# A change to a kernel

A Trainium2 kernel in raw Bass. Each change is traced through the code before it is run; then its result is given, and at the end why.

## The inputs

From the reference program:

~~~python
D_MODEL = 1024
BATCH = 1
SEQ = 512
DEPTH = 1
GRID_W = 64
CTX_LEN = 256
DA_HEADS = 4
DA_HEAD_DIM = 64
DA_V_DIM = 2 * DA_HEAD_DIM
DA_WIDTH = DA_HEADS * DA_V_DIM
HG_HEADS = 4
HG_HEAD_DIM = 128
HG_WIDTH = HG_HEADS * HG_HEAD_DIM
MIX_WIDTH = DA_WIDTH + HG_WIDTH
IN_WIDTH = 3 * DA_WIDTH + 5 * HG_WIDTH
SPLITS = (DA_WIDTH, 2 * DA_WIDTH, 3 * DA_WIDTH, 3 * DA_WIDTH + HG_WIDTH,
          3 * DA_WIDTH + 2 * HG_WIDTH, 3 * DA_WIDTH + 3 * HG_WIDTH, 3 * DA_WIDTH + 4 * HG_WIDTH)
CTX_KV_END = 3 * DA_WIDTH + 3 * HG_WIDTH
CTX_SPLITS = (DA_WIDTH, 2 * DA_WIDTH, 2 * DA_WIDTH + HG_WIDTH, 2 * DA_WIDTH + 2 * HG_WIDTH)
CHUNK = 64
Q_BLOCK = 128
N_EXPERTS = 16
CAPACITY_FACTOR = 2
EXPERT_FF = 1024
ROPE_THETA = 10000.0
NORM_EPS = 1e-6
N_MIXERS = 3
N_LAYERS_A = len(range(0, DEPTH, N_MIXERS))
N_LAYERS_B = len(range(1, DEPTH, N_MIXERS))
N_LAYERS_C = len(range(2, DEPTH, N_MIXERS))
RMS_EPS = 1e-6
D_FF = 4 * D_MODEL
CONV_W = 4
GDN_DK = 128
GDN_DV = 128
def setup_inputs(seed=0):
    out = dict(first_inputs(seed))
    for name, value in second_inputs(seed + 1).items():
        if name != "x":
            out[name + "_2"] = value
    return out
def setup_inputs(seed=0):
    import zlib
    import numpy as np
    out = dict(_drawn_inputs(seed))
    spreads = {}
    factors = {'norm_post_ffn': 3.047,
     'norm_mix_g_2': 3.326,
     'norm_mlp_g_2': 11.962,
     'gdn_o_norm_g_2': 18.12,
     'final_norm_g_2': 7.689}
    for name, (base, spread) in spreads.items():
        noise = np.random.default_rng([zlib.crc32(name.encode()), seed]).standard_normal(out[name].shape)
        drawn = base * np.exp(spread * noise) if base else spread * noise
        out[name] = jnp.asarray(drawn.astype(out[name].dtype))
    for name, factor in factors.items():
        out[name] = (out[name] * factor).astype(out[name].dtype)
    return out
~~~

## The kernel

This version passes the check below. Parts that the changes do not touch are left out, as marked.

~~~python
import math
import numpy as np
import concourse.bass as bass
import concourse.mybir as mybir
F32 = mybir.dt.float32
F32R = mybir.dt.float32r
U8 = mybir.dt.uint8
ALU = mybir.AluOpType
ACT = mybir.ActivationFunctionType
AX = mybir.AxisListType
P = 128
D = 1024
KD = D // P
T = 512
TC = 256
TT = T // P
CT = TC // P
TA = T + TC
AT = TA // P
COLS = 512
GRID_W = 64
HEADS = 4
# ... lines 23 to 26 left out
CAP = 2 * T // EXPERTS
# ... lines 28 to 31 left out
LEVELS = [1, 2, 4, 8, 16, 32, 64]
KB = 1024
V_C, V_CCTX, V_PREMIX, V_PREFFN, V_MIX2, V_MLP2, V_BADA, V_LB = 0, 8, 16, 24, 32, 40, 48, 96
V_ROWS = 112
# ... lines 36 to 40 left out
def shape_constants():
# ... lines 42 to 50 left out
    after = (i[:, None] > i[None, :]).astype(np.float32)
# ... lines 52 to 61 left out
    for L in LEVELS:
        b = i // L
# ... lines 64 to 76 left out
def allocate(nc):
    base = (nc.sbuf_base + 31) // 32 * 32
    def place(name, shape, at, dtype=F32):
        return nc.alloc_sbuf_tensor_at(name, shape, dtype, offset=base + at)
# ... lines 81 to 86 left out
    m.after = m.table[:, 3 * P:4 * P]
# ... lines 88 to 92 left out
    m.masks = place("masks", [P, 2 * len(LEVELS), P], at, U8)
    at += 2 * len(LEVELS) * P
    m.near_masks = place("near_masks", [P, len(LEVELS) - 1, P // 2], at, U8)
    at += (len(LEVELS) - 1) * P // 2
# ... lines 97 to 115 left out
    def arena(name, shape, kb, dtype=F32):
        size = int(np.prod(shape[1:])) * (1 if dtype == U8 else 4)
        assert kb * KB + size <= 122 * KB + 0, name
        return place(name, shape, work + int(kb * KB), dtype)
    def scratch(name, shape, kb, dtype=F32):
        return place(name, shape, kb * KB, dtype)
    def small(name, shape, at, dtype=F32):
        return place(name, shape, gates + at, dtype)
# ... lines 124 to 161 left out
def stream(eng, m, I, first, last, freed=None):
# ... lines 163 to 171 left out
def split_buffers(m, tag, places):
    return [[m.arena(f"{tag}_{n}{b}", [P, KD * P], kb + off, F32R) for n, off in (("hi", 0), ("lo", 4))]
            for b, kb in enumerate(places)]
def shaped(part, by_rows):
    return part[:, :].rearrange("p (k n) -> p k n", n=COLS if by_rows else P)
def product3(pe, out, a, b, start, stop):
    for i, (x, y) in enumerate(((a[0], b[0]), (a[0], b[1]), (a[1], b[0]))):
# ... lines 179 to 187 left out
def modulation(nc, m, I):
    rows = m.arena("vec_rows", [V_ROWS, P], 72)
# ... lines 190 to 217 left out
    with nc.Block() as block:
        @block.sync
        def _(sp):
            spans = [("c", V_C), ("norm_pre_mix", V_PREMIX), ("norm_pre_ffn", V_PREFFN),
                     ("norm_mix_g_2", V_MIX2), ("norm_mlp_g_2", V_MLP2), ("b_ada", V_BADA)]
            for name, at in spans:
                src = I[name].rearrange("o (k p) -> (o k) p", p=P)
                sp.dma_start(rows[at:at + src.shape[0], :], src).then_inc(rows_in, 16)
            sp.dma_start(rows[V_CCTX:V_CCTX + KD, :], I["c_ctx"].rearrange("(k p) -> k p", p=P)).then_inc(rows_in, 16)
            sp.dma_start(rows[V_LB:V_ROWS, :], I["hg_lower_bound"].rearrange("l d (h p) -> (l d h) p", p=P)).then_inc(rows_in, 16)
            sp.dma_start(conv_rows[:, :], I["gdn_conv_w_2"][0].rearrange("j (k p) -> (j k) p", p=P)).then_inc(rows_in, 16)
            sp.dma_start(m.table[:, :], I["k_table"]).then_inc(table_in, 16)
            sp.dma_start(x[:, 0:CT, :], I["ctx"][0].rearrange("(t p) d -> p t d", p=P)).then_inc(x_in[0], 16)
            sp.dma_start(x[:, CT:AT, :], I["x"][0].rearrange("(t p) d -> p t d", p=P)).then_inc(x_in[1], 16)
# ... lines 232 to 242 left out
        def _(pe):
            def turn(k):
# ... lines 245 to 248 left out
                for t in range(AT):
                    if k == 0:
                        pe.wait_ge(xn_ready, t + 1)
                    o = bank[:, b + 1, t * P:(t + 1) * P] if t < CT else bank[:, b, (t - CT) * P:(t - CT + 1) * P]
# ... lines 253 to 256 left out
            pe.transpose(bank[:, 0, 0:V_ROWS], rows[:, :], m.ident[0:V_ROWS, 0:V_ROWS])
# ... lines 258 to 275 left out
        def _(act):
            act.wait_ge(vecs_ready, 1)
            act.activation(sig[:, :], m.vecs[:, V_C:V_C + 16], ACT.Sigmoid).then_inc(sig_ready, 1)
            for t in range(AT):
                act.wait_ge(x_in[0 if t < CT else 1], 16)
# ... lines 281 to 286 left out
            for k in range(KD):
                act.wait_ge(turned, k + 1)
                act.activation(m.hT[:, k, 0:TC], bank[:, 5 + 2 * (k % 2), 0:TC], ACT.Copy).then_inc(ctx_out, 1)
        @block.vector
        def _(dve):
# ... lines 292 to 304 left out
            for k in range(KD):
                dve.wait_ge(turned, k + 1)
                dve.tensor_copy(m.hT[:, k, TC:TA], bank[:, 4 + 2 * (k % 2), :]).then_inc(lat_out, 1)
# ... lines 308 to 311 left out
            bias = m.vecs[:, V_BADA:V_BADA + 16].rearrange("p (g j) -> p g j", j=4).unsqueeze(3).to_broadcast([P, 4, 4, 2])
            link(dve.tensor_tensor(m.mod[:, 0:16, :].rearrange("p (g j) s -> p g j s", j=4), cols, bias, ALU.add))
            g = m.vecs[:, V_PREMIX:V_PREMIX + KD].unsqueeze(2).to_broadcast([P, KD, 2])
            dve.scalar_tensor_tensor(out=m.a1[:, :, :], in0=m.mod[:, 8:16, :], scalar=1.0, in1=g,
                                     op0=ALU.add, op1=ALU.mult)
def project_in(nc, m, I):
    bank = m.bank
    h = (m.arena("hT_hi", [P, KD, TA], 98, F32R), m.scratch("hT_lo", [P, KD, TA], 32, F32R))
# ... lines 320 to 325 left out
    for s, (name, major, ctx) in enumerate((("v", 0, 1), ("qT", 1, 0), ("kT", 1, 1), ("zf", 1, 1), ("zb", 1, 1),
                                            ("hv", 0, 1), ("hqT", 1, 0), ("hg", 0, 0))):
        dst = m.proj[name]
        off = 0 if ctx else TC
# ... lines 330 to 332 left out
        for i in range(4):
            if major:
                made = [len(units) + n for n in range(2 if ctx else 1)]
                units.append((TC, T, dst[:, i, TC - off:TC - off + T]))
                if ctx:
                    units.append((0, TC, dst[:, i, 0:TC]))
# ... lines 339 to 347 left out
    lat, ctx = slice(TC, TA), slice(0, TC)
# ... lines 349 to 360 left out
    full = 2 * len(LEVELS) * P
    wide_masks = m.arena("wide_masks", [P, full + (len(LEVELS) - 1) * P // 2], 32)
# ... lines 363 to 388 left out
    with nc.Block() as block:
        @block.sync
        def _(sp):
            for n, name in enumerate(("q1", "k1", "q2", "k2")):
# ... lines 393 to 396 left out
        def _(pe):
# ... lines 398 to 403 left out
            for q, (s, i, by_rows, made) in enumerate(quarters):
# ... lines 405 to 431 left out
        def _(pool):
# ... lines 433 to 435 left out
            for r, u in enumerate(turns):
# ... lines 437 to 548 left out
def attention(nc, m, I):
# ... lines 550 to 554 left out
    e = m.arena("exp_scores", [P, 2, 2, TA], 92)
    a = m.arena("softmax_diff", [P, 2, TA], 104)
    aT = m.arena("softmax_diff_T", [P, 2, TA], 110)
# ... lines 558 to 571 left out
    def scores(n, i):
        b = 3 * (n % 2)
        return bank[:, b:b + 3, :].rearrange("p a n -> p (a n)")[:, i * TA:(i + 1) * TA]
    pv = bank[:, 7, 2 * P:3 * P]
    with nc.Block() as block:
# ... lines 577 to 580 left out
        def _(pe):
            def turn(w):
# ... lines 583 to 587 left out
                for i, (b, first, count) in enumerate(HALVES):
# ... lines 589 to 591 left out
            def score(n):
# ... lines 593 to 595 left out
                for i, c0 in ((0, 0), (1, 0), (0, TC), (1, TC), (0, 2 * TC), (1, 2 * TC)):
                    c1 = c0 + TC
# ... lines 598 to 624 left out
        def _(act):
# ... lines 626 to 631 left out
            for n in range(N + 2):
                if n < N:
                    exp_of(n, 0)
                    exp_of(n, 1)
                if 1 <= n <= N:
                    w = n - 1
                    for i, (b, first, count) in enumerate(HALVES):
                        act.wait_ge(turned, 2 * w + i + 1)
                        act.activation(aT[:, w % 2, first * P:(first + count) * P], bank[:, b, 0:count * P], ACT.Copy).then_inc(diffT_ready, 1)
                if n % 2 == 0 and n < N:
                    d, h = divmod(n // 2, HEADS)
                    act.activation(m.kl[d][:, h, :], z[d][:, h, :], ACT.Identity, bias=m.ones[:, 0:1], scale=-1.0)
                if n >= 2:
                    w = n - 2
                    h, t = units[w]
                    act.wait_ge(pv_ready, w + 1)
                    act.activation(out[:, t, h * P:(h + 1) * P], pv, ACT.Copy, scale=ri[:, w, 0:1]).then_inc(pv_out, 1)
        @block.vector
        def _(dve):
            def bias_of(n, i):
                dve.wait_ge(scores_ready, n + 1)
                dve.tensor_reduce(mx[:, n, i:i + 1], scores(n, i), AX.X, ALU.max).then_inc(max_ready, 1)
                dve.wait_ge(max_ready, 2 * n + i + 1)
                dve.tensor_scalar(nb[:, n, i:i + 1], mx[:, n, i:i + 1], -SCALE, None, ALU.mult).then_inc(bias_ready, 1)
            def difference(n):
                dve.wait_ge(exp_ready, 2 * n + 2)
                dve.reciprocal(ri[:, n, :], rs[:, n, :]).then_inc(inv_ready, 1)
                dve.wait_ge(inv_ready, 2 * n + 1)
                dve.scalar_tensor_tensor(out=ratio[:, n, 0:1], in0=rs[:, n, 0:1], scalar=ri[:, n, 1:2], in1=m.neg_lam[:, :],
                                         op0=ALU.mult, op1=ALU.mult).then_inc(inv_ready, 1)
                dve.wait_ge(inv_ready, 2 * n + 2)
                if n >= 2:
                    dve.wait_ge(turned, 2 * (n - 1))
                dve.scalar_tensor_tensor(out=a[:, n % 2, :], in0=e[:, n % 2, 1, :], scalar=ratio[:, n, 0:1], in1=e[:, n % 2, 0, :],
                                         op0=ALU.mult, op1=ALU.add).then_inc(diff_ready, 1)
            for i in range(2):
                bias_of(0, i)
            for n in range(N):
                if n + 1 < N:
                    for i in range(2):
                        bias_of(n + 1, i)
                difference(n)
def recurrence(nc, m, I):
    bank, q, hv = m.bank, m.proj["hqT"], m.proj["hv"]
    z = (m.proj["zf"], m.proj["zb"])
    kl, qr, S = m.kl, m.qr, m.states
    nL = len(LEVELS)
    H = HEADS
    B = P // 2
    near = m.arena("h_near", [P, H * TT, B], 28)
    spare = [m.scratch("hg_total0", [P, H * TA // 2], 56), m.arena("hg_total1", [P, H * TA // 2], 112)]
    late = [m.arena(f"hg_late{d}", [P, H * TA // 8], 118 + 1.5 * d) for d in range(2)]
    m.rest_rows = m.arena("ada_rows2", [P, 2, COLS], 112)
    bias = m.small("ada_bias_rows", [P, 2, COLS], 4 * KB)
    norm = m.arena("ada_norm_rows", [P, 2, COLS], 24)
    rest_done = m.sem("rest_done")
    squares = m.arena("da_square", [P, P], 121)
    squared = m.sem("da_squared")
    bias_set, bias_in, bias_added = m.sem("ada_bias_set"), m.sem("ada_bias_in"), m.sem("ada_bias_added")
    kT = [m.arena(f"hkT{d}", [P, AT, COLS], 32 + 12 * d) for d in range(2)]
    sides = ((1, 0), (0, 1))
    orders = ([0, 1, 2, 3, 4], [1, 0, 5, 4, 3])
    turns = [(d, c) for d in range(2) for c in orders[d]]
    gains = [(d, j) for d in range(2) for j in range(len(orders[d]))]
    cross = nL - 1
    gain_bank = (0, 1, 6, 7, 4, 5, 2, 3, 0, 1)
    def total(d, l):
        if l >= 4:
            at = H * TA // 8 - H * TA // 2 ** (l - 1)
            return late[d][:, at:at + H * TA // 2 ** l]
        src = (z[d][:, :, :].rearrange("p h t -> p (h t)"), spare[d], z[d][:, :, :].rearrange("p h t -> p (h t)"), spare[d])[l]
        return src[:, 0:H * TA // LEVELS[l]]
    def halves(t, L):
        return t[:, :, :].rearrange("p h t -> p (h t)").rearrange("p (n two l) -> p n two l", two=2, l=L)
    def lat_halves(t, L):
        return t[:, :, :].rearrange("p h (n two l) -> p h n two l", two=2, l=L)
    def cut(h):
        return slice(h * P, (h + 1) * P)
    def pair(l):
        b = 2 * (l % 3)
        return bank[:, b:b + 2, :].rearrange("p a n -> p (a n)").rearrange("p (u n) -> p u n", n=B)
    diag_bank = bank[:, 6:8, :].rearrange("p a n -> p (a n)").rearrange("p (u n) -> p u n", n=B)
# ... lines 714 to 719 stand in the diff
    state = [m.sem(f"state_ready{d}") for d in range(2)]
    with nc.Block() as block:
        @block.sync
        def _(sp):
            sp.wait_ge(bias_set, 2)
            for g in range(8):
                at = (2 * D + g * COLS)
                q = 32 * (g % 4)
                sp.dma_start(bias[q:q + 1, g // 4, :], I["b_ada"][0:1, at:at + COLS]).then_inc(bias_in, 16)
            for g, name, at in ((0, "norm_post_mix", 0), (1, "norm_post_mix", COLS), (6, "norm_post_ffn", 0), (7, "norm_post_ffn", COLS)):
                q = 32 * (g % 4)
                sp.dma_start(norm[q:q + 1, g // 4, :], I[name][0:1, at:at + COLS]).then_inc(bias_in, 16)
            stream(sp, m, I, S_REST + 2, S_EXP, lambda s: (rest_done, s - S_REST + 1))
            sp.wait_ge(bias_in, 12 * 16)
        @block.gpsimd
# ... lines 735 to 740 stand in the diff
                src = total(d, l).rearrange("p (n two) -> p n two", two=2)
                if l:
# ... lines 743 to 748 stand in the diff
                rows = lat_halves(qr[d], L)[:, :, :, qh, :]
                far = total(d, l).rearrange("p (h n two) -> p h n two", h=H, two=2)[:, :, TC // (2 * L):, kh:kh + 1]
                dve.wait_ge(q_side[d], l + 1)
# ... lines 752 to 762 stand in the diff
                    dve.wait_ge(read_out, l)
                mask = m.near_masks[:, l, :].unsqueeze(1).to_broadcast([P, H * TT, B])
                dve.copy_predicated(near[:, :, :], mask, pair(l)).then_inc(read_out, 1)
            for d in range(2):
                dve.tensor_tensor(qr[d][:, :, :], q[:, :, :], z[d][:, :, TC:TA], ALU.mult).then_inc(q_side[d], 1)
            for l, L in enumerate(LEVELS):
                for d in range(2):
                    grow_total(d, l)
                for d in range(2):
                    dve.wait_ge(product[d], l + 1)
                    if d == 0 and l == 0:
                        dve.wait_ge(diag, 1)
                    if l:
                        dve.wait_ge(total_ready[d], l)
                    grow_key(d, l, L)
                    grow_query(d, l, L)
                if l < cross:
# ... lines 780 to 785 stand in the diff
            for n, (d, j) in enumerate(gains):
                dve.wait_ge(gain, n + 1)
                b = gain_bank[n]
                if j == 0:
                    dve.tensor_copy(S[d][:, 0], bank[:, b, :]).then_inc(state[d], 1)
                    continue
                if j == 1:
                    dve.wait_ge(total_ready[d], nL)
                dve.wait_ge(state[d], j)
                for h in range(H):
                    at = h * AT + orders[d][j]
                    ins = dve.scalar_tensor_tensor(out=S[d][:, j, cut(h)], in0=S[d][:, j - 1, cut(h)], scalar=total(d, nL)[:, at:at + 1],
                                                   in1=bank[:, b, cut(h)], op0=ALU.mult, op1=ALU.add)
                ins.then_inc(state[d], 1)
        @block.tensor
        def _(pe):
            def levels(l, L, d):
                qh, kh = sides[d]
                out = pair(l)
                for h in range(H):
                    for c in range(TT):
                        u = h * TT + c
                        if L < B:
                            for i in range(2):
                                at = c * P + i * B
                                mm = pe.matmul(out[i * B:(i + 1) * B, u, :].rearrange("p (n two l) -> p n two l", two=2, l=L)[:, :, qh, :],
                                               kl[d][:, h, TC + at:TC + at + B],
                                               qr[d][:, h, at:at + B].rearrange("p (n two l) -> p n two l", two=2, l=L)[:, :, qh, :],
                                               start=True, stop=True)
                        else:
                            t, s = c * P + qh * B, c * P + kh * B
                            mm = pe.matmul(out[kh * B:(kh + 1) * B, u, :], kl[d][:, h, TC + s:TC + s + B],
                                           qr[d][:, h, t:t + B], start=True, stop=True)
                mm.then_inc(product[d], 1)
            def diagonal():
                for h in range(H):
                    for c in range(TT):
                        for d in range(2):
                            for i in range(2):
                                at = c * P + i * B
                                mm = pe.matmul(diag_bank[i * B:(i + 1) * B, h * TT + c, :], kl[d][:, h, TC + at:TC + at + B],
                                               q[:, h, at:at + B], start=(d == 0), stop=(d == 1), skip_group_check=True)
                mm.then_inc(diag, 1)
            diagonal()
            for l, L in enumerate(LEVELS):
                for d in range(2):
                    pe.wait_ge(q_side[d], l + 1)
                    if l:
                        pe.wait_ge(k_side[d], l)
                    if l >= 3:
                        pe.wait_ge(read_out, l - 2)
                    levels(l, L, d)
                if l == 0:
                    pe.wait_ge(diag_out, 1)
                for j in ((0, 1), (2,), (3,), (4,), (5,), (6,), (7,))[l]:
# ... lines 841 to 847 stand in the diff
                    pe.wait_ge(kT_ready, g - 3)
                for h in range(H):
                    mm = pe.transpose(bank[:, b, cut(h)], kl[d][:, h, cut(c)], m.ident)
                mm.then_inc(k_turned, 1)
            for n, (d, j) in enumerate(gains):
                pe.wait_ge(kT_ready, min(n + 3, len(turns)))
                if n == 0:
                    pe.wait_ge(cross_out, 2)
                if n == 2:
                    pe.wait_ge(bias_added, 1)
                if n >= 8:
                    pe.wait_ge(state[0], n - 7)
                c = orders[d][j]
                for h in range(H):
                    mm = pe.matmul(bank[:, gain_bank[n], cut(h)], kT[d][:, c, cut(h)], hv[:, c, cut(h)], start=True, stop=True)
                mm.then_inc(gain, 1)
        @block.scalar
        def _(act):
            act.wait_ge(diag, 1)
            act.activation(near[:, :, :], diag_bank, ACT.Copy).then_inc(diag_out, 1)
            for t in range(TT):
                for h in range(HEADS):
                    n = t * HEADS + h
                    if n:
                        act.wait_ge(squared, n)
                    act.activation(squares[:, :], m.mix_da[:, t, h * P:(h + 1) * P], ACT.Square, accum_out=m.da_ss[:, t, h:h + 1]).then_inc(squared, 1)
            for d in range(2):
                qh, kh = sides[d]
                act.wait_ge(product[d], nL)
                act.activation(m.scores[kh * B:(kh + 1) * B, :, :].rearrange("p h (c n) -> p (h c) n", n=P)[:, :, qh * B:(qh + 1) * B],
                               pair(cross)[kh * B:(kh + 1) * B], ACT.Copy).then_inc(cross_out, 1)
            for g, (d, c) in enumerate(turns):
                act.wait_ge(k_turned, g + 1)
                if c == orders[d][0]:
                    act.wait_ge(total_ready[d], 4)
                    act.wait_ge(q_side[d], 4)
                act.activation(kT[d][:, c, :], bank[:, 2 + g % 4, :], ACT.Copy).then_inc(kT_ready, 1)
            act.wait_ge(read_out, cross)
            for i in range(2):
                act.activation(m.scores[i * B:(i + 1) * B, :, :].rearrange("p h (c n) -> p (h c) n", n=P)[:, :, i * B:(i + 1) * B],
                               near[i * B:(i + 1) * B], ACT.Copy)
def mix_outputs(nc, m, I):
    bank, hv, hg, da = m.bank, m.proj["hv"], m.proj["hg"], m.mix_da
    sq = m.scratch("mix_square", [P, 2, COLS], 56)
    o = m.scratch("mix_o", [P, 2, COLS], 60)
    sel = m.cos.rearrange("p (g n) -> p g n", g=4)
    sel_ready, gates_ready, gates_out, cols_ready, quarter_in = [
        m.sem(f"rest_{n}") for n in ("sel_ready", "gates", "gates_out", "cols", "quarter_in")]
    mod_ready = m.sem("rest_mod")
    sd = m.arena("mix_sd", [P, TT + 1, TT * HEADS], 120)
    ss = m.arena("mix_ss", [P, TT, HEADS], 120.5)
    rstd = m.arena("mix_rstd", [P, TT + 1, TT * HEADS], 121)
    o_ready, squared, summed, rooted, inverse, scaled = [
        m.sem(f"mix_{n}") for n in ("o_ready", "squared", "summed", "rooted", "inverse", "scaled")]
    da_rooted, da_inverse = m.sem("mix_da_rooted"), m.sem("mix_da_inverse")
    weights_in = m.sem("mix_weights_in")
    w = m.arena("mix_norm_w", [P, 2], 119.5)
    def heads(v):
        return v.rearrange("p (h v) -> p h v", v=P)
    def wide(v):
        return v.unsqueeze(2).to_broadcast([P, HEADS, P])
    with nc.Block() as block:
        @block.sync
        def _(sp):
            sp.dma_start(w[:, 0:1], I["da_subln"].rearrange("o p -> p o")).then_inc(weights_in, 16)
            sp.dma_start(w[:, 1:2], I["hg_norm"].rearrange("o p -> p o")).then_inc(weights_in, 16)
            sp.dma_start(m.vecs[:, V_PREFFN:V_PREFFN + KD].rearrange("p (r j) -> p r j", r=2),
                         I["norm_pre_ffn"][0, :].rearrange("(r p j) -> p r j", r=2, j=4)).then_inc(quarter_in, 16)
            sp.wait_ge(weights_in, 32)
        @block.tensor
        def _(pe):
            for c in range(TT):
                lat = slice(c * P, (c + 1) * P)
                for h in range(HEADS):
                    cut = slice(h * P, (h + 1) * P)
                    pe.matmul(bank[:, c, cut], m.scores[:, h, lat], hv[:, CT + c, cut], start=True, stop=False)
                    pe.matmul(bank[:, c, cut], m.qr[0][:, h, lat], m.states[0][:, 1 + c, cut], start=False, stop=False)
                    mm = pe.matmul(bank[:, c, cut], m.qr[1][:, h, lat], m.states[1][:, 1 + TT - 1 - c, cut], start=False, stop=True)
                mm.then_inc(o_ready, 1)
            pe.wait_ge(sel_ready, 1)
# ... lines 928 to 953 left out
        def _(dve):
            dve.tensor_copy(sel, m.ident.rearrange("p (g n) -> p g n", g=4)[:, :, 0:1].to_broadcast([P, 4, P])).then_inc(sel_ready, 1)
# ... lines 956 to 959 left out
            dve.tensor_tensor(both, both, rstd[:, TT, :].unsqueeze(2).to_broadcast([P, TT * HEADS, P]), ALU.mult)
            for c in range(TT + 1):
# ... lines 962 to 964 left out
                if c:
# ... lines 966 to 972 left out
                    if n == 0:
                        dve.wait_ge(weights_in, 32)
                        dve.tensor_scalar(m.mix_w[:, 0:HEADS], w[:, 0:1].to_broadcast([P, HEADS]), 1.0 - LAMBDA_INIT, None, ALU.mult)
                        dve.tensor_copy(m.mix_w[:, HEADS:2 * HEADS], w[:, 1:2].to_broadcast([P, HEADS]))
# ... lines 977 to 985 left out
def turn_features(nc, m, tag, sources, dst, scale=None, shift=None, loads=None):
# ... lines 987 to 989 left out
    with nc.Block() as block:
# ... lines 991 to 995 left out
        def _(pe):
            for k, tiles in enumerate(sources):
                for t, src in enumerate(tiles):
# ... lines 999 to 1026 left out
def norm_steps(m, tag, x, xn, st, gate=None, gated=None, weight=None, quarters=False):
# ... lines 1028 to 1034 left out
    def total(t):
        return bank[:, 2 * t:2 * t + 2, :].rearrange("p a n -> p (a n)")
# ... lines 1037 to 1065 left out
    def dve_add(dve, t):
        if gate is None:
            dve.wait_ge(n.ready, 2 * t + 2)
            dve.tensor_tensor(x[:, t, :], x[:, t, :], total(t), ALU.add).then_inc(n.added, 1)
# ... lines 1070 to 1222 left out
def route(nc, m, I):
# ... lines 1224 to 1242 left out
    with nc.Block() as block:
# ... lines 1244 to 1265 left out
        def _(dve):
# ... lines 1267 to 1270 left out
            dve.tensor_tensor(lg[:, :, :], raw, st[:, 0, :].unsqueeze(2).to_broadcast([P, TT, E]), ALU.subtract).then_inc(logit_less, 1)
# ... lines 1272 to 1274 left out
            dve.tensor_tensor(aff[:, :, :], ex[:, :, :], st[:, 2, :].unsqueeze(2).to_broadcast([P, TT, E]), ALU.mult).then_inc(aff_ready, 1)
# ... lines 1276 to 1389 left out
def experts(nc, m, I):
    bank = m.bank
    H = CAP
# ... lines 1393 to 1417 left out
    at = {slab: S_EXP + n for n, slab in enumerate(EXPERT_SLABS)}
# ... lines 1419 to 1424 left out
    with nc.Block() as block:
# ... lines 1426 to 1433 left out
        def _(pe):
# ... lines 1435 to 1449 left out
            def up_product(e, name, b, part_ready, ready):
                for r in range(2):
                    s = at[name, e, r]
                    slab_wait(pe, m, s)
                    for k in range(4):
                        for half in range(2):
                            mm = pe.matmul(bank[half * H:(half + 1) * H, b, :], xin[:, 4 * r + k, (e % 2) * H:(e % 2 + 1) * H],
# ... lines 1457 to 1464 left out
            def down_product(e):
# ... lines 1466 to 1468 left out
                for r in range(2):
                    s = at["d", e, r]
                    slab_wait(pe, m, s)
                    for k in range(4):
                        for half in range(2):
                            mm = pe.matmul(bank[half * H:(half + 1) * H, 7, :], hidT[:, k, r * H:(r + 1) * H],
# ... lines 1475 to 1515 left out
        def _(act):
            def take_in(i):
# ... lines 1518 to 1526 left out
                for r in range(2):
                    for half in range(2):
                        act.activation(m.slot_aff[half * H:(half + 1) * H, 2 * i + r:2 * i + r + 1],
                                       bank[r * H:(r + 1) * H, 3, r:r + 1], ACT.Copy).then_inc(slot_aff_ready, 1)
            take_in(0)
            for e in range(EXPERTS + 1):
# ... lines 1533 to 1544 left out
                if e:
# ... lines 1546 to 1549 left out
                    for half in range(2):
                        act.activation(m.y[0][r * H:(r + 1) * H, half * COLS:(half + 1) * COLS], bank[half * H:(half + 1) * H, 7, :],
# ... lines 1552 to 1554 left out
        def _(dve):
            def mark(i):
                if i:
                    dve.wait_ge(onehot_used, i)
                dve.tensor_tensor(m.onehot[:, :, :].rearrange("p t (e c) -> p t e c", c=H),
                                  m.slot.unsqueeze(1).unsqueeze(1).to_broadcast([P, TT, 2, H]),
                                  m.posT[:, :, 2 * i:2 * i + 2].unsqueeze(3).to_broadcast([P, TT, 2, H]),
# ... lines 1562 to 1582 left out
            for e in range(EXPERTS + 1):
# ... lines 1584 to 1600 left out
                if e:
                    i, r = divmod(e - 1, 2)
                    for half in range(2):
                        dst = slice(r * H, (r + 1) * H), slice(half * COLS, (half + 1) * COLS)
                        dve.wait_ge(y_hi, 2 * (e - 1) + half + 1)
                        dve.tensor_tensor(m.y[1][dst], bank[half * H:(half + 1) * H, 7, :], m.y[0][dst], ALU.subtract).then_inc(y_lo, 1)
            tail.vector(dve)
def gdn_project(nc, m, I):
# ... lines 1609 to 1633 left out
    with nc.Block() as block:
# ... lines 1635 to 1688 left out
        def _(dve):
# ... lines 1690 to 1697 left out
            for u in range(QKV):
                x, a = bank[:, u % 8, :], acc[:, u % 2, :]
                if u == AHEAD + 2:
                    dve.wait_ge(rates_out, 1)
                    dve.wait_ge(rb_in, 32)
                    dve.tensor_tensor(tm[:, 0], m.rates[:, :, 0:GH], rb[:, 1, :].unsqueeze(1).to_broadcast([P, TT, GH]), ALU.add).then_inc(softplus, 1)
# ... lines 1704 to 1707 left out
                if u == AHEAD + 5:
# ... lines 1709 to 1714 left out
                    dve.tensor_tensor(m.g[:, :, :], tm[:, 0], rb[:, 0, :].unsqueeze(1).to_broadcast([P, TT, GH]), ALU.mult)
# ... lines 1716 to 1777 left out
def gdn_pairs(nc, m, I):
# ... lines 1779 to 1828 left out
    with nc.Block() as block:
        @block.gpsimd
        def _(pool):
            def after_of(p):
# ... lines 1833 to 1835 left out
                pool.tensor_tensor(heads(gm[:, p % 2, :]), m.after.unsqueeze(1).to_broadcast([P, 4, P]),
                                   m.g[:, c, hs].unsqueeze(2).to_broadcast([P, 4, P]), ALU.mult).then_inc(gm_ready, 1)
            def mask(p):
                b = pair(p)[2]
                pool.wait_ge(dots_read, 2 * p + 2)
                pool.tensor_tensor(m.qkT[:, b], m.qkT[:, b], m.upto.unsqueeze(1).to_broadcast([P, 4, P]), ALU.mult).then_inc(masked, 1)
            after_of(0)
            after_of(1)
            for p in range(NP):
                hh, c, b, hs = pair(p)
                pool.wait_ge(beta_ready, hh + 1)
                pool.tensor_tensor(m.negA[:, b], m.after.unsqueeze(1).to_broadcast([P, 4, P]),
                                   m.neg_beta[:, c, hs].unsqueeze(2).to_broadcast([P, 4, P]), ALU.mult).then_inc(nb_ready, 1)
# ... lines 1849 to 1853 left out
        def _(pe):
            def turn(n):
# ... lines 1856 to 1866 left out
                if kind == G:
                    for t in range(TT):
                        for i, tri in enumerate((m.upto, m.after, m.ones[:, :])):
# ... lines 1870 to 1939 left out
        def _(dve):
            link = chain(dve, step)
            def take(n):
# ... lines 1943 to 1945 left out
                if kind == V:
                    dve.wait_ge(turned, count((K, Q, V), n + 1))
                    dve.tensor_tensor(tokens(m.vtok, h), unit_bank(n),
                                      beta_len[:, :, h:h + 1].to_broadcast([P, TT, P]), ALU.mult).then_inc(v_out, 1)
# ... lines 1950 to 1962 left out
            dve.tensor_copy(m.inv_upper.rearrange("p c g s n -> p (c g s) n"),
                            m.inv_ident[:, :].unsqueeze(1).to_broadcast([P, TT * GH, B]))
# ... lines 1965 to 1995 left out
def gdn_inverse(nc, m, I):
# ... lines 1997 to 2003 left out
    masks = m.arena("inv_masks", [P, len(LEVELS), B], 120.5, U8)
# ... lines 2005 to 2008 left out
    last = len(LEVELS) - 1
# ... lines 2010 to 2025 left out
    with nc.Block() as block:
# ... lines 2027 to 2030 left out
        def _(pool):
            for d in range(2):
                pool.tensor_copy(masks[half(d), :, :], m.masks[half(d), 0:len(LEVELS), half(d)]).then_inc(masks_set, 1)
            pool.wait_ge(masks_set, 2)
            pool.tensor_tensor(m.qkT[:, NB - 1], m.qkT[:, NB - 1], m.upto.unsqueeze(1).to_broadcast([P, 4, P]), ALU.mult).then_inc(last_masked, 1)
# ... lines 2036 to 2039 left out
            for t in range(TT):
# ... lines 2041 to 2044 left out
                pool.tensor_tensor(heads, heads, w[:, :].unsqueeze(1).to_broadcast([P, GH, P]), ALU.mult)
# ... lines 2046 to 2137 left out
        def _(dve):
            dve.wait_ge(masks_set, 2)
            for r, (l, c) in enumerate(rounds):
                dve.wait_ge(delta, r + 1)
                if l < last:
                    if r >= TT:
                        dve.wait_ge(lower_ready, r - TT + 1)
                    dve.copy_predicated(upper[:, c].rearrange("p g s n -> p s g n"),
                                        masks[:, l].unsqueeze(1).unsqueeze(1).to_broadcast([P, 2, G, B]),
# ... lines 2147 to 2150 left out
def gdn_scan(nc, m, I):
    bank = m.bank
    NB = TT * 2
    S = m.arena("gdn_state", [P, 2, COLS], 112)
# ... lines 2155 to 2163 left out
    with nc.Block() as block:
# ... lines 2165 to 2226 left out
        def _(dve):
            for c in range(TT):
# ... lines 2229 to 2238 left out
                for g in range(2):
                    n = 2 * c + g
                    dve.wait_ge(new_ready, n + 1)
                    dve.tensor_tensor(late[:, g, :].rearrange("p (h n) -> p h n", h=4),
                                      bank[:, 4 + g, :].rearrange("p (h n) -> p h n", h=4),
                                      m.decays[:, 1, c, 4 * g:4 * g + 4].unsqueeze(2).to_broadcast([P, 4, P]),
# ... lines 2245 to 2412 left out
def mlp(nc, m, I, out):
# ... lines 2414 to 2435 left out
        return sum(n is None for _, _, _, n in quarters[:q])
    with nc.Block() as block:
# ... lines 2438 to 2447 left out
        def _(pe):
            for u in range(AHEAD):
                ahead_product(pe, m, u, [shaped(b, False) for b in bufs[u]], h_parts, slice(T // 2, T)).then_inc(used, 1)
            for q, (s, i, g, n) in list(enumerate(quarters))[AHEAD:]:
# ... lines 2452 to 2471 left out
        def _(act):
# ... lines 2473 to 2477 left out
            for q, (s, i, g, n) in enumerate(quarters):
# ... lines 2479 to 2506 left out
        def _(dve):
# ... lines 2508 to 2512 left out
            for q, (s, i, g, n) in enumerate(quarters):
# ... lines 2514 to 2551 left out
def build(nc, I, out, stop=None, dump=None):
    m = allocate(nc)
    m.slab_loaded = [nc.alloc_semaphore(f"slab_loaded{i}") for i in range(SLOTS + 1)]
    m.slabs = [m.ring[:, i] for i in range(RING)] + [
        m.arena(f"expert_slab{i}", [P, KD, COLS], kb)[:, :, :] for i, kb in enumerate((0, 16, 106, 32, 64))]
    m.xn1 = m.arena("xn1", [P, AT, D], 24)
    m.hT = m.arena("hT", [P, KD, TA], 60)
    m.proj = {
        "qT": m.arena("qT", [P, HEADS, T], 0), "kT": m.arena("kT", [P, HEADS, TA], 8),
        "v": m.arena("v", [P, AT, COLS], 20), "zf": m.arena("zf", [P, HEADS, TA], 32),
        "zb": m.arena("zb", [P, HEADS, TA], 44), "hv": m.arena("hv", [P, AT, COLS], 56),
# ... lines 2563 to 2569 left out
    m.kl = (m.scratch("hk0", [P, HEADS, TA], 32), m.scratch("hk1", [P, HEADS, TA], 44))
# ... lines 2571 to 2603 left out
    def sem(name):
        held.append(nc.alloc_semaphore(name))
        return held[-1]
    m.sem = sem
# ... lines 2608 to 2627 left out
def kernel(**inputs):
# ... lines 2629 to 2633 left out
    I = {name: nc.dram_tensor(name, a.shape, mybir.dt.from_np(a.dtype), kind="ExternalInput").ap()
# ... lines 2635 to 2639 left out
~~~

## The check

Each version is built for the chip and then run in the instruction-level simulator with its race detector on. The run must end, and the outputs must be finite and agree with the reference within bounds. A version can fail by a data race, a semaphore race, a deadlock, NaN or inf, wrong values, a read of memory that it has not written, or a refusal by the build. The simulator fills memory that was never written with NaN and refuses most reads of bytes that still belong to an earlier tile.

## Change 1, to the kernel above

~~~diff
--- before.py
+++ after.py
@@ -714,6 +714,7 @@
     diag, diag_out, read_out, cross_out = m.sem("h_diag"), m.sem("h_diag_out"), m.sem("h_read_out"), m.sem("h_cross_out")
     q_side = [m.sem(f"q_side{d}") for d in range(2)]
     k_side = [m.sem(f"k_side{d}") for d in range(2)]
+    k_ctx = [m.sem(f"k_context{d}") for d in range(2)]
     product = [m.sem(f"h_product{d}") for d in range(2)]
     total_ready = [m.sem(f"h_total{d}") for d in range(2)]
     k_turned, kT_ready, gain = m.sem("hk_turned"), m.sem("hkT_ready"), m.sem("state_gain")
@@ -735,6 +736,15 @@
         def _(pool):
             pool.memset(bias[:, :, :], 0.0).then_inc(bias_set, 1)
             pool.memset(norm[:, :, :], 1.0).then_inc(bias_set, 1)
+            for l, L in enumerate(LEVELS):
+                for d in range(2):
+                    qh, kh = sides[d]
+                    rows = kl[d][:, :, 0:TC].rearrange("p h (n two l) -> p h n two l", two=2, l=L)[:, :, :, kh, :]
+                    far = total(d, l).rearrange("p (h n two) -> p h n two", h=H, two=2)[:, :, 0:TC // (2 * L), qh:qh + 1]
+                    if l:
+                        pool.wait_ge(total_ready[d], l)
+                        pool.wait_ge(k_ctx[d], l)
+                    pool.tensor_tensor(rows, rows, far.to_broadcast([P, H, far.shape[2], L]), ALU.mult).then_inc(k_ctx[d], 1)
         @block.vector
         def _(dve):
             def grow_total(d, l):
@@ -743,6 +753,8 @@
                     dve.wait_ge(total_ready[d], l)
                     dve.wait_ge(k_side[d], l)
                     dve.wait_ge(q_side[d], l + 1)
+                    if l < 3:
+                        dve.wait_ge(k_ctx[d], l)
                 dve.tensor_tensor(total(d, l + 1), src[:, :, 0], src[:, :, 1], ALU.mult).then_inc(total_ready[d], 1)
             def grow_query(d, l, L):
                 qh, kh = sides[d]
@@ -752,11 +764,11 @@
                 dve.tensor_tensor(rows, rows, far.to_broadcast([P, H, far.shape[2], L]), ALU.mult).then_inc(q_side[d], 1)
             def grow_key(d, l, L):
                 qh, kh = sides[d]
-                rows = halves(kl[d], L)[:, :, kh, :]
-                far = total(d, l).rearrange("p (n two) -> p n two", two=2)[:, :, qh:qh + 1]
+                rows = kl[d][:, :, TC:TA].rearrange("p h (n two l) -> p h n two l", two=2, l=L)[:, :, :, kh, :]
+                far = total(d, l).rearrange("p (h n two) -> p h n two", h=H, two=2)[:, :, TC // (2 * L):, qh:qh + 1]
                 if l:
                     dve.wait_ge(k_side[d], l)
-                dve.tensor_tensor(rows, rows, far.to_broadcast([P, far.shape[1], L]), ALU.mult).then_inc(k_side[d], 1)
+                dve.tensor_tensor(rows, rows, far.to_broadcast([P, H, far.shape[2], L]), ALU.mult).then_inc(k_side[d], 1)
             def read(l):
                 dve.wait_ge(diag_out, 1)
                 if l:
@@ -780,6 +792,7 @@
                     read(l)
             dve.wait_ge(rest_done, 8)
             dve.wait_ge(bias_in, 12 * 16)
+            dve.wait_ge(k_ctx[1], 4)
             dve.tensor_tensor(m.rest_rows[:, :, :], bank[:, 6:8, :], bias[:, :, :], ALU.add).then_inc(bias_added, 1)
             dve.wait_ge(bias_added, 1)
             dve.tensor_tensor(m.rest_rows[:, :, :], m.rest_rows[:, :, :], norm[:, :, :], ALU.mult).then_inc(bias_added, 1)
@@ -841,7 +854,7 @@
                     slab_wait(pe, m, S_REST + j)
                     ada_rows(pe, m, 6, m.ring[:, slot_of(S_REST + j)].rearrange("p a b -> p (a b)"), 8, j, 0, 7).then_inc(rest_done, 1)
             for g, (d, c) in enumerate(turns):
-                pe.wait_ge(k_side[d], nL)
+                pe.wait_ge(k_ctx[d] if c < CT else k_side[d], nL)
                 b = 2 + g % 4
                 pe.wait_ge(read_out, cross)
                 if g >= 4:
~~~

### Trace

1. Hunks in order.
   - Two new semaphores, `k_ctx[0]` and `k_ctx[1]`.
   - GpSimd, after its two memsets, gains 14 in-place multiplies (7 levels, 2 directions) on `kl[d][:, :, 0:TC]`, reading `total(d, l)`.
   - `grow_total` gains `wait_ge(k_ctx[d], l)` for l = 1, 2.
   - `grow_key` shrinks to columns TC:TA, with a per-head `far`.
   - DVE waits for `k_ctx[1]` ≥ 4 before writing `rest_rows`.
   - The PE key transposes wait on `k_ctx[d]` when c < 2, and otherwise on `k_side[d]`, for 7.

2. Shapes. H = 4, TA = 768, TC = 256, so `total(d, l)` holds 3072/2^l values, or 768/L per head.
   - L = 1: `far` views [P, 4, 384, 2] and keeps n 0:128 on Pool and 128: (256) on DVE. `rows` is [P, 4, 128, 1] on Pool and [P, 4, 256, 1] on DVE.
   - L = 8: 48 pairs per head, 16 on Pool and 32 on DVE.
   - L = 64: 6 pairs, 2 and 4.
   - A head is 6 × 128 columns, so the old flat `halves` pairing never crossed a head, and 256 is a multiple of 2L at every level. The two parts together multiply the same columns by the same factors, with kh and qh unchanged. The values agree.

3. Is the Pool operand legal? All three operands are fp32 in SBUF, with three free dims (h, n, l) and a zero step in `far`. DVE's `grow_query` already uses the same three-dim form, and the Trainium skill names the `tensor_tensor` layout as three 3-D patterns. It bars GpSimd from PSUM, which is not touched here. No illegal operand shows.

4. Where do the totals live? l = 0 and 2 are in `z[d]`; l = 1 and 3 are in `spare[d]`; l ≥ 4 are in separate pieces of `late[d]` (level 4 at 0:192, 5 at 192:288, 6 at 288:336, 7 at 336:360). Does DVE overwrite a total that Pool is still reading?
   - `grow_total(d, 1)` writes total 2 over total 0, and waits for `k_ctx[d]` ≥ 1, which is Pool level 0 complete.
   - `grow_total(d, 2)` writes total 3 over total 1, and waits for 2.
   - `grow_total(d, 3)` and later write fresh `late` pieces, so they need no wait.
   - `grow_total(d, 0)` writes `spare`, which Pool has not read yet.
   The `l < 3` limit covers exactly the levels that reuse memory.

5. Does Pool read each total after it is written? Pool level l waits for `total_ready[d]` ≥ l. `grow_total(d, l-1)` makes the l-th increment, so level 1 sees 1, level 3 sees 3 and level 6 sees 6. Level 0 reads `z[d]` and `kl[d]` from earlier blocks, which DVE and PE also read unguarded here. The in-place chain on one `kl[d]` is held by `wait_ge(k_ctx[d], l)`; the other direction's buffer is separate. Each core keeps its own partitions in any case.

6. Do Pool's key writes meet other accesses to `kl`? `diagonal` and `levels` address `TC + at` and `TC + s`, that is columns 256 and up, and `grow_key` now does the same. Columns 0:256 are read only by transposes with c = 0 or 1, which wait for `k_ctx[d]` ≥ 7: all seven Pool levels. For c = 2 to 5, `k_side[d]` ≥ 7 is the seven DVE levels. Orders [0,1,2,3,4] and [1,0,5,4,3] pick the right semaphore on each turn.

7. The first transpose no longer waits for `k_side`. ACT then writes `kT[d]` at arena 32 + 12d, the bytes of `zf` and `zb`. Could total 2 there still be in use by DVE or Pool?
   - First turn, d = 0, c = 0: ACT waits for `k_turned` ≥ 1, `total_ready[0]` ≥ 4 and `q_side[0]` ≥ 4. The query wait covers level 2, since the count starts at 1 with the initial product.
   - DVE's key at level 2 is covered because PE passed `wait_ge(k_side[d], l)` with l = 6 for both directions before any transpose.
   - Pool's level 2 read is covered by `k_ctx[0]` ≥ 7 on that turn.
   - The first d = 1 turn is c = 1, also a context turn, so it waits for `k_ctx[1]` ≥ 7 before `zb` is overwritten.

8. PSUM on the earlier transpose: it uses banks 2 to 5. `pair(4)` is banks 2, 3 and `pair(5)` is 4, 5. `wait_ge(read_out, cross)`, that is 6, still stands before it, so both have been read. `pair(6)` in banks 0, 1 is untouched by transposes, and `cross_out` ≥ 2 still guards the first gain.

9. `rest_rows` is 4 KiB at arena 112, over `spare[1]` (6 KiB at 112). Pool reads totals 1 and 3 of direction 1 there. The new `wait_ge(k_ctx[1], 4)` means Pool level 3 is complete for d = 1, and the level 1 read came before it. DVE's own readers are complete too: PE's later levels and DVE's own chained waits put them earlier. Level 4 and up read `late` at 118, outside 112 to 116.

10. Other writers that could catch a lagging Pool.
   - `squares` starts at 121, while `late[1]` ends at 121.
   - `near` is at 28 to 32, `norm` at 24 to 28, both clear of `z`.
   - State writes follow `gain`, and the gain matmuls sit behind all ten transposes on PE, hence behind both `k_ctx` at 7.
   - `m.scores` has its placement left out, and ACT writes it perhaps while Pool is at level 3. It is 8 KiB and live in `mix_outputs`, where scratch 56 to 64 and `rest_rows` are also in use, so it cannot lie on `spare[0]`; over `spare[1]` it would strike `rest_rows` or `late[1]`, both still needed. It cannot share `kT`'s bytes either.

11. Is there a cycle? Pool level 0 needs nothing from DVE. DVE level 1 needs Pool level 0, and Pool level 1 needs total 1, made at DVE level 0. DVE level 2 needs Pool level 1. From l = 3 on DVE does not wait on Pool until `k_ctx[1]` ≥ 4, which needs `total_ready` ≥ 3 only. Pool level 6 needs total 6, made by DVE at l = 5, which depends on PE levels that precede the transposes. The memsets stay ahead of the Pool loop, so `bias_set` still reaches 2 for SP. Nothing closes on itself.

12. Semaphore use: each `k_ctx[d]` has one incrementing engine, with successive increments ordered by its own wait, and all waits are monotone thresholds. `total_ready[d]` gains only a waiter.

13. Weighing: no step left a fault standing. The riskiest new access is Pool's lagging read of the shared total buffers, in `z`, `spare[0]` and `spare[1]`. It is closed by `dve.wait_ge(k_ctx[d], l)` for l < 3, by `dve.wait_ge(k_ctx[1], 4)`, and for `kT` by the context-first turn's wait for 7. The forecast is that the version passes; the small remaining doubt is the left-out buffer placements.

Verdict before the run: it passes the check (chance of passing: 88 in 100).

### Result

The version passed the check. It also gave the right result on a Trainium2 chip.

## Why change 1 passed

A near version failed with a data race:

~~~text
RaceCondition: Single-core race (core 0)
WRITE(ada_rows2_3002) without proper synchronization with prior op READ(hg_total1_2999) which is Pool instruction #28, but this WRITE is only synchronized with Pool instructions through #24.
Prior Instruction I-3064 :  PL TensorTensor wait:S[k_context1]>=3 out=[dt.float32@hk1_85_set+8:[[3072, 128], [768, 4], [16, 16], [1, 8]]] in=[dt.float32@hk1_85_set+8:[[3072, 128], [768, 4], [16, 16], [1, 8]], dt.float32@hg_total1_2999_set:[[1536, 128], [96, 4], [2, 16], [0, 8]]] op=AluOpType.mult  update:S[k_context1]++1
[cut]
~~~

From that version to this one:

~~~diff
--- before.py
+++ after.py
@@ -793,4 +793,5 @@
             dve.wait_ge(rest_done, 8)
             dve.wait_ge(bias_in, 12 * 16)
+            dve.wait_ge(k_ctx[1], 4)
             dve.tensor_tensor(m.rest_rows[:, :, :], bank[:, 6:8, :], bias[:, :, :], ALU.add).then_inc(bias_added, 1)
             dve.wait_ge(bias_added, 1)
~~~

The easiest place to break is the reuse of the level-total buffers. `m.rest_rows` takes 4 KiB at arena 112, and `hg_total1`, which holds totals 1 and 3 of direction 1, takes 6 KiB at the same offset. Before the change only DVE read these totals in the level loop. Now GpSimd reads them too, and may lag.

DVE's last wait on Pool for that direction inside the loop is `dve.wait_ge(k_ctx[d], l)` under `if l < 3`, so at most 2, which covers Pool levels 0 and 1. Pool's level 3 multiply still reads total 3. `dve.wait_ge(k_ctx[1], 4)` stands before the write of `m.rest_rows` and makes that multiply complete.

The near version differs by that one line, and its message names the pair: WRITE of `ada_rows2` against READ of `hg_total1` by I-3064. I-3064 waits for `k_context1` at 3, and its total steps 96 per head with 16 pairs: 768/8 = 96 and 256/16 = 16, so L = 8, level 3.

The rule, from the code and the message: a new reader on another engine must be waited for before its bytes are reused. The other reuses in this block hold by the `l < 3` waits and by the PE waits for `k_ctx[d]` at 7.

The trace in hindsight. The forecast was right. Step 9 decided it: it found `rest_rows` over `spare[1]`, Pool's reads of totals 1 and 3 there, and the wait for 4 that the near version lacks. Recounted: 1536 floats are 6 KiB at 112 to 118, and level 3 of direction 1 makes the fourth increment. Step 4's `late` pieces and step 7's count of 4 for `q_side` also recount correctly. Step 10 rested on left-out lines for the placement of `m.scores`, arguing from which buffers stay live; the pass settles that doubt for the checker, and the right result on the chip agrees.

To carry over. When part of an engine's work moves to another engine, list every buffer the moved instructions read and each later write over those bytes under any name, and check that the writer waits for the new engine's last read.
